# A change to a kernel

A Trainium2 kernel in raw Bass. Each change is traced through the code before it is run; then its result is given, and at the end why.

## The inputs

From the reference program:

~~~python
D_MODEL = 1024
BATCH = 1
SEQ = 512
DEPTH = 2
CHUNK = 64
N_MIXERS = 2
RET_HEADS = 4
RET_DK = D_MODEL // RET_HEADS
RET_DV = 2 * RET_DK
RET_QK = RET_HEADS * RET_DK
RET_VW = RET_HEADS * RET_DV
ROPE_BASE = 10000.0
ATT_HEADS = 16
ATT_DH = D_MODEL // ATT_HEADS
PAST_CHUNKS = 8
BAND_PAST = PAST_CHUNKS * CHUNK
BAND = (PAST_CHUNKS + 1) * CHUNK
MAX_REL = 256
REL_TABLE = MAX_REL + CHUNK
D_FF = 4 * D_MODEL
EPS = 1e-6
DEPTH_2 = 1
HEAD_DIM = 64
A_HEADS = 4
B_HEADS = 4
C_HEADS = 8
C_KV_HEADS = 2
A_W = A_HEADS * HEAD_DIM
B_W = B_HEADS * HEAD_DIM
C_QW = C_HEADS * HEAD_DIM
C_KVW = C_KV_HEADS * HEAD_DIM
N_BRANCH = 3
IN_SIZES = (A_W, A_W, A_W, B_W, B_W, B_W, B_HEADS, C_QW, C_KVW, C_KVW, D_MODEL, D_MODEL, D_MODEL)
IN_COLS = sum(IN_SIZES)
MOBA_BLOCK = 256
MOBA_TOPK = 3
Q_BLOCK = 128
WINDOW = 128
NUM_BUCKETS = 32
MAX_DISTANCE = 4096
D_FF_2 = 2816
CONV_WIDTH = 3
NEG = -1e30
SCALE = HEAD_DIM ** -0.5
_drawn_inputs = setup_inputs
def setup_inputs(seed=0):
    out = dict(first_inputs(seed))
    for name, value in second_inputs(seed + 1).items():
        if name != "x":
            out[name + "_2"] = value
    return out
def setup_inputs(seed=0):
    import zlib
    import numpy as np
    out = dict(_drawn_inputs(seed))
    spreads = {}
    factors = {'ret_gn_g': 4.621,
     'att_rel_bias': 23.024,
     'b_f_2': 22.136,
     'sinks_2': 7.701,
     'conv_b_2': 4.025,
     'mlp_norm_g': 4.037,
     'ln1_2': 3.106,
     'ln2_2': 3.851}
    for name, (base, spread) in spreads.items():
        noise = np.random.default_rng([zlib.crc32(name.encode()), seed]).standard_normal(out[name].shape)
        drawn = base * np.exp(spread * noise) if base else spread * noise
        out[name] = __import__('jax').numpy.asarray(drawn.astype(out[name].dtype))
    for name, factor in factors.items():
        out[name] = (out[name] * factor).astype(out[name].dtype)
    return out
~~~

## The kernel

This version passes the check below. Parts that the changes do not touch are left out, as marked.

~~~python
from contextlib import ExitStack
import numpy as np
import concourse.bass as bass
from concourse import mybir
F32 = mybir.dt.float32
F32R = mybir.dt.float32r
ALU = mybir.AluOpType
ACT = mybir.ActivationFunctionType
P = 128
S = 512
D = 1024
KT = D // P
TT = S // P
# ... lines 14 to 19 left out
RH, RK, RV, CH = 4, 256, 512, 64
# ... lines 21 to 23 left out
HEAD, WINDOW = 64, 128
FF2 = 2816
PAIRS = FF2 // P
GROUPS = [6, 6, 6, 4]
SCALE = HEAD ** -0.5
# ... lines 29 to 34 left out
C_CW = C_GN + RH * RV // P
C_CB = C_CW + 3 * 2 * PAIRS
# ... lines 37 to 44 left out
N_UNITS = U_RET + U_MLP + U_ATT + U_MLP + U_HEADS + U_MERGE + U_WO + U_GLU
P_AT, P_W = [0, 128, 384, 768], [128, 256, 384, 512]
# ... lines 47 to 56 stand in the diff
    def __init__(self, b, a=0, i=None):
        self.b, self.a, self.i = b, a, i
    def __add__(self, n):
        return Lin(self.b + n, self.a, self.i)
    def __sub__(self, n):
        return self + -n
    def __mul__(self, n):
        return Lin(self.b * n, self.a * n, self.i)
    def __floordiv__(self, n):
        assert self.a % n == 0
        return Lin(self.b // n, self.a // n, self.i)
    def __mod__(self, n):
        assert self.a % n == 0
        return self.b % n
    def val(self):
        if not self.a or self.i is None:
            return self.b
        x = self.i if self.a == 1 else self.i * self.a
        return x + self.b if self.b else x
    def fold(self, m):
        return Lin(self.b % m, self.a, self.i)
    def positive(self):
        return self.b > 0 or bool(self.a)
def lin(x):
    return x if isinstance(x, Lin) else Lin(x)
def holder(sem):
    k = [0]
    def hold(eng, *waits):
        counts = [lin(count).val() for _, count in waits]
        counts = [c if isinstance(c, int) else eng.to_reg(c) for c in counts]
        if any(not isinstance(c, int) for c in counts):
            k[0] = k[0] % 16 + 1
            eng.wait_ge(sem, k[0])
        for (of, count), c in zip(waits, counts):
            assert lin(count).b > 0 or not lin(count).a
            if lin(count).positive():
                eng.wait_ge(of, c)
# ... lines 94 to 105 left out
    def step(self, pe=1, t=1):
        self.u, self.pe, self.t = self.u + 1, self.pe + pe, self.t + t
def wait(eng, sem, count):
    count = lin(count)
    assert count.b > 0 or not count.a, count.b
    if count.positive():
        eng.wait_ge(sem, count.val())
def build(nc, stream, x_t, cols, wf, f_bias, sinks, rel_pad, rel_2, c_rope, c_decay, c_sq, c_tri, c_sel,
          c_onehot, c_masked, out):
    strips = nc.dram_tensor("bias_strips", (12, P, STRIP), F32, kind="Internal").ap()
    with ExitStack() as ctx:
        def sb(name, shape, dt=F32):
            return ctx.enter_context(nc.sbuf_tensor(name, shape, dt))
        def sem(name):
            return ctx.enter_context(nc.semaphore(name))
        raw = sb("raw", [P, RING, UNIT])
        h = sb("h", [P, KT, S])
        rbc = sb("rbc", [P, S])
# ... lines 124 to 126 left out
        arena = sb("arena", [P, 17 * S])
# ... lines 128 to 142 left out
        banks = [ctx.enter_context(nc.psum_tensor(f"bank{n}", [P, S], F32)) for n in range(8)]
        def f_at(tile, n=1):
            return arena[:, tile * S:(tile + n) * S]
        def r_at(tile, n=1):
            return arena_r[:, tile * S:(tile + n) * S]
        def f32(ap):
            return ap.bitcast(F32)
# ... lines 150 to 152 left out
        ms, sd, rcol = small[:, 0, 0:4], small[:, 1, 0:4], small[:, 2, 0:4]
# ... lines 154 to 182 left out
        products_done = sem("products_done")
        tile_read = sem("tile_read")
# ... lines 185 to 231 left out
        class Heads:
            def __init__(self, n):
                self.scores = sem(f"{n}_scores")
# ... lines 235 to 238 left out
                self.probs = sem(f"{n}_probs")
                self.turned = sem(f"{n}_turned")
# ... lines 241 to 246 stand in the diff
                self.bias = [sem(f"{n}_bias0"), sem(f"{n}_bias1")]
        att = Heads("att")
        hyb = Heads("hyb")
        att_v = sem("att_v")
# ... lines 251 to 256 stand in the diff
        wf_h = sem("wf_h")
        wf_l = sem("wf_l")
# ... lines 259 to 309 left out
        af = [f_at(5), f_at(6)]
        bias = [f_at(7), f_at(8)]
        vf = arena[:, 9 * S:17 * S].rearrange("p (a t d) -> p a t d", a=8, t=TT)
        of = [f_at(9 + n) for n in range(KT)]
        sq2 = [f_at(9 + n) for n in range(4)]
        acc2 = f_at(13)
        def pair_tile(pair, a=0, b=P):
            if not pair.a:
                return arena[a:b, (9 + pair.b) * S:(10 + pair.b) * S]
# ... lines 319 to 334 stand in the diff
        ol = [r_at(8 + n) for n in range(KT)]
        gf = [f_at(n) for n in range(3)]
# ... lines 337 to 339 left out
        mg_h = [r_at(16 + n) for n in range(KT)]
        mg_l = [r_at(24 + n) for n in range(5)] + [r_at(n) for n in range(3)]
# ... lines 342 to 348 left out
        def _(sp):
# ... lines 350 to 367 left out
        def _(pe):
            at = Place()
            def mm3(dst, left, right, start, stop, check=True):
                (lh, ll), (rh, rl) = left, right
                kw = {} if check else {"skip_group_check": True}
                pe.matmul(dst, lh, rh, start=start, stop=False, **kw)
                pe.matmul(dst, lh, rl, start=False, stop=False, **kw)
                return pe.matmul(dst, ll, rh, start=False, stop=stop, **kw)
# ... lines 376 to 504 left out
            def mlp(q, n, base):
# ... lines 506 to 509 left out
                with pe.Fori(0, 3) as i:
                    at.enter(i, 16, 16, 16)
                    proj(us, first=[(u_lo, Lin(base, 8, i))])
                    for _ in range(7):
                        proj(us)
                    for _ in range(8):
                        proj()
                    at.leave(3)
                proj(us, first=[(u_lo, base + 24)])
# ... lines 519 to 526 stand in the diff
                    places = [(2, 0), (4, 0), (2, 128), (3, 0)]
                for t, (b, o) in enumerate(places):
# ... lines 529 to 536 stand in the diff
                m.then_inc(sm.scores, 1)
# ... lines 538 to 546 stand in the diff
                        m = pe.transpose(banks[b][:, o + (t - j) * P:o + (t - j) * P + P],
                                         pf[par][:, src:src + P], ident[:, :])
                m.then_inc(sm.turned, 1)
            def weigh(sm, hd, values, kind):
# ... lines 551 to 567 stand in the diff
                    proj()
                if half is not None:
                    two_tiles(attended, (xl_ready, 24) if half == 0 else None)
# ... lines 571 to 602 stand in the diff
            def spread_first():
# ... lines 604 to 611 left out
            for k in range(KT):
                m = mm3(banks[2][0:4, :], (wf_hi[:, k, :], wf_lo[:, k, :]), (x_hi[:, k, :], x_lo[:, k, :]),
                        k == 0, k == KT - 1)
            m.then_inc(f_done, 1)
            wait(pe, tile_read, at.t)
            pe.wait_ge(h_normed, KT)
# ... lines 618 to 627 stand in the diff
                if s == 1:
                    pe.wait_ge(cum_row, 1)
                if s >= 1:
                    hd = s - 1
                    turn(hyb, Lin(hd), hd % 2, "causal" if hd < 8 else "window")
                if s in HYB_UNITS or s in GATE_STEPS:
                    proj()
                if s == -1:
                    pe.wait_ge(f_row_ready, 1)
                    for t in range(TT):
# ... lines 638 to 644 stand in the diff
                              start=True, stop=True).then_inc(cum_bc, 1)
# ... lines 646 to 658 stand in the diff
                    for t in range(TT):
                        m = pe.matmul(banks[5][0:4, t * P:S], flog[:, 4 * t:4 * t + 4], tri_sb[:, 0:S - t * P],
                                      start=(t == 0), stop=(t == TT - 1))
                    m.then_inc(cum_done, 1)
            wait(pe, tile_read, at.t)
# ... lines 664 to 667 left out
            def branches(c):
# ... lines 669 to 675 left out
                m.then_inc(products_done, 1)
# ... lines 677 to 691 left out
            def down(g):
                first_pair = sum(GROUPS[:g])
# ... lines 694 to 718 left out
        def _(act):
            hold = holder(xh_ready)
            at = Place()
            next_split_made = [False]
            def split(ahead=LEAD):
                if next_split_made[0]:
                    next_split_made[0] = False
                    return
                u = at.u + ahead
                if u.a == 0 and u.b >= N_UNITS:
                    return
                wait(act, raw_landed[u % RING], (u // RING + 1) * 16)
                wait(act, products_done, at.pe)
                act.activation(w_hi[:, u % RING, :], raw[:, u % RING, :], ACT.Copy).then_inc(hi_ready, 1)
# ... lines 733 to 858 left out
            def mlp_up(base):
                for j in range(KT):
                    split()
                    at.step()
                    wait(act, u_ready, lin(base) + (j + 1))
                    act.activation(uh[j], uf[j % 2], ACT.Copy).then_inc(u_hi, 1)
# ... lines 865 to 877 left out
            def exps(sm, hd, par, window=False):
                hold(act, (sm.negmax, hd + 1))
                for t in range(TT):
                    a, w = (CP_AT[t], CP_W[t]) if window else (P_AT[t], P_W[t])
                    act.activation(pf[par][:, a:a + w], pf[par][:, a:a + w], ACT.Exp, bias=nm[par][:, t:t + 1],
# ... lines 883 to 907 stand in the diff
                    split()
# ... lines 909 to 930 stand in the diff
                    at.step(1, 0)
                wait(act, products_done, at.pe)
                for t in range(TT):
# ... lines 934 to 952 stand in the diff
            act.wait_ge(gains_made, 1)
# ... lines 954 to 976 stand in the diff
                if s in HYB_UNITS or s in GATE_STEPS:
                    split()
                    at.step()
                if 0 <= s < 16:
                    if s >= 8:
                        par = s % 2
                        act.wait_ge(hyb.negmax, s + 1)
# ... lines 984 to 992 stand in the diff
                if s == 0:
# ... lines 994 to 996 left out
                    act.activation(cum_sb, banks[5][0:4, :], ACT.Copy, scale=-1.0).then_inc(cum_row, 1)
                if s >= 1:
# ... lines 999 to 1006 stand in the diff
            act.wait_ge(hyb.o, 16)
            def merged_hi(c):
                wait(act, merged, c + 1)
                act.activation(mg_h[c.b] if not c.a else arena_r[:, bass.ds((c * S + 16 * S).val(), S)],
                               mf_at(c), ACT.Copy).then_inc(xh_ready, 1)
            split()
            at.step(1, 0)
            for j in range(KT):
                act.activation(oh[j], of[j], ACT.Copy).then_inc(o_hi, 1)
            for c in range(2):
                split()
                at.step(1, 0)
                wait(act, tile_read, at.t)
# ... lines 1020 to 1046 left out
            def his(pair):
                tile = (pair - 1).fold(12)
                hold(act, (s_ready, pair + 1))
                act.activation(sh_all[:, bass.ds(tile.val(), 1), :].rearrange("p a n -> p (a n)"), sf[pair.b % 2],
                               ACT.Copy).then_inc(s_hi, 1)
            def glu_pair(pair, first=False):
                for n in range(2):
# ... lines 1054 to 1057 left out
                    act.activation(cy[2 * (pair.b % 2) + n], cz[2 * (pair.b % 2) + n][:, 2:S + 2], ACT.Identity,
                                   scale=col(k + (C_CW + 2 * 2 * PAIRS)), bias=col(k + C_CB)).then_inc(conv_0, 1)
# ... lines 1060 to 1085 left out
        def _(dve):
            hold = holder(xh_ready)
            at = Place()
            next_split_made = [False]
            def split(ahead=LEAD):
                if next_split_made[0]:
                    next_split_made[0] = False
                    return
                u = at.u + ahead
                if u.a == 0 and u.b >= N_UNITS:
                    return
                wait(dve, hi_ready, u + 1)
                s = u % RING
                dve.tensor_tensor(w_lo[:, s, :], raw[:, s, :], f32(w_hi[:, s, :]), ALU.subtract).then_inc(lo_ready, 1)
# ... lines 1100 to 1261 left out
            def mlp_up(base):
                for j in range(KT):
                    split()
                    at.step()
                    scaled(zf[j % 2]).then_inc(tile_read, 1)
                    wait(dve, tile_read, at.t)
                    dve.scalar_tensor_tensor(uf[j % 2], zf[j % 2], 0.0, zf[j % 2], ALU.max, ALU.mult)\
                        .then_inc(u_ready, 1)
                    wait(dve, u_hi, lin(base) + (j + 1))
                    dve.tensor_tensor(ul[j], uf[j % 2], f32(uh[j]), ALU.subtract).then_inc(u_lo, 1)
# ... lines 1272 to 1285 left out
            def maxima(sm, hd, par, n_bias, kind, sink=None):
                hold(dve, (sm.scores, hd + 1), *([n_bias] if n_bias is not None else []))
                window = kind == "window"
                places = [(2, 0), (2, 128), (3, 0), (3, 256)] if window else [(2, 0), (4, 0), (2, 128), (3, 0)]
                for t, (b, o) in enumerate(places):
# ... lines 1291 to 1297 left out
                    dve.tensor_tensor_reduce(pf[par][:, a:a + w], banks[b][:, o:o + w], bt, 1.0, LOWEST,
                                             ALU.add, ALU.max, mx[par][:, t:t + 1]).then_inc(sm.biased, 1)
                wait(dve, sm.biased, hd * 4 + 4)
                if sink is None:
                    dve.tensor_scalar(nm[par], mx[par], -1.0, None, ALU.mult).then_inc(sm.negmax, 1)
                else:
# ... lines 1304 to 1310 stand in the diff
                    dve.tensor_tensor(pt_l[:, a:a + w], banks[b][:, o:o + w], f32(pt_h[:, a:a + w]),
                                      ALU.subtract).then_inc(sm.turned_lo, 1)
# ... lines 1313 to 1375 stand in the diff
            last_tiles(5, C_BOTH, 1)
            rms(BOTH)
# ... lines 1378 to 1387 stand in the diff
                if kk == 1:
                    dve.wait_ge(first_spread, 1)
                if kk:
                    for j in range(3 * kk - 3, min(3 * kk, KT)):
                        dve.scalar_tensor_tensor(h[:, j, :], h[:, j, :], col(C_FIN + j), banks[3][:, :],
# ... lines 1393 to 1400 stand in the diff
            dve.tensor_scalar(nsink, sink_b, -1.0, None, ALU.mult).then_inc(sink_ready, 1)
            split()
            at.step()
            scaled(hc_f).then_inc(tile_read, 1)
# ... lines 1405 to 1411 stand in the diff
                    if 4 <= s < 8:
# ... lines 1413 to 1415 left out
                    maxima(hyb, Lin(s), s % 2, (hyb.bias[s % 2], BIAS_COUNT[s]) if BIAS_COUNT[s] else None, kind,
                           None if s < 8 else SINK_OF[s - 8])
                if s == 0:
                    dve.wait_ge(f_act, 1)
                    dve.tensor_scalar(fe, fe, 1.0, None, ALU.add).then_inc(f_step, 1)
# ... lines 1421 to 1426 left out
                if 0 <= s < 8:
                    inverse(hyb, Lin(s), s % 2)
                elif 8 <= s < 16:
                    dve.wait_ge(hyb.exp, 4 * s + 4)
                    dve.wait_ge(sink_exp, s - 7)
# ... lines 1432 to 1444 stand in the diff
                                      banks[6][:, 0:16].rearrange("p (t a) -> p t a", t=TT),
                                      fb_b.unsqueeze(1).broadcast_to([P, TT, 4]), ALU.add).then_inc(f_step, 1)
                    dve.wait_ge(f_step, 1)
                    dve.scalar_tensor_tensor(fn, fl, -1.0, fl, ALU.mult, ALU.min).then_inc(f_step, 1)
                if s == 0:
                    dve.wait_ge(f_act, 2)
                    dve.wait_ge(f_step, 4)
                    dve.tensor_tensor(flog, fl, fn, ALU.subtract).then_inc(f_step, 1)
            def merged_lo(c):
                wait(dve, xh_ready, c + (48 + 1))
                if c.a:
                    hi, lo = (arena_r[:, bass.ds((c * S + n * S).val(), S)] for n in (16, 24))
                else:
                    hi, lo = mg_h[c.b], mg_l[c.b]
                dve.tensor_tensor(lo, mf_at(c), f32(hi), ALU.subtract).then_inc(xl_ready, 1)
            def gates(c, between=None):
                for g, b in enumerate((0, 1, 5)):
                    split()
                    at.step(1, 0)
                    wait(dve, products_done, at.pe)
                    dve.tensor_tensor(gf[g], banks[b][:, :], rbc[:, :], ALU.mult).then_inc(gate_read, 1)
                    if between:
                        between(g)
            def branches(c, gate):
                split()
                at.step(1, 0)
                wait(dve, products_done, at.pe)
                wait(dve, merged, c)
                for g in range(3):
                    wait(dve, gate_sig, c * 3 + (g + 1))
                    dve.tensor_tensor(mt[g], banks[2 + g][:, :], gate[g], ALU.mult).then_inc(branch_read, 1)
                wait(dve, branch_read, c * 3 + 3)
                dve.tensor_tensor(mt[3], mt[0], mt[1], ALU.add).then_inc(merge_a, 1)
                wait(dve, merge_a, c + 1)
                dve.tensor_tensor(mf_at(c), mt[3], mt[2], ALU.add).then_inc(merged, 1)
            def o_los(g):
                for j in range(4 * g, min(4 * g + 4, KT)):
                    wait(dve, o_hi, j + 1)
                    dve.tensor_tensor(ol[j], of[j], f32(oh[j]), ALU.subtract).then_inc(o_lo, 1)
# ... lines 1484 to 1506 left out
            def taps(pair, n):
                par = pair.b % 2
# ... lines 1509 to 1514 left out
            def product(pair):
                par = pair.b % 2
# ... lines 1517 to 1567 left out
        def _(pool):
            hold = holder(xh_ready)
# ... lines 1570 to 1671 left out
def rope_tables():
    half = RK // 2
# ... lines 1674 to 1720 left out
    for hd in range(RH):
        for at in (hd * RK, hd * RK + P, D + hd * RK, D + hd * RK + P):
# ... lines 1723 to 1826 left out
~~~

## The check

Each version is built for the chip and then run in the instruction-level simulator with its race detector on. The run must end, and the outputs must be finite and agree with the reference within bounds. A version can fail by a data race, a semaphore race, a deadlock, NaN or inf, wrong values, a read of memory that it has not written, or a refusal by the build. The simulator fills memory that was never written with NaN and refuses most reads of bytes that still belong to an earlier tile.

## Change 1, to the kernel above

~~~diff
--- before.py
+++ after.py
@@ -47,10 +47,14 @@
 T_AT, T_W = [0, 512, 896, 1152], [512, 384, 256, 128]
 CP_AT, CP_W = [0, 128, 384, 640], [128, 256, 256, 256]
 CT_AT, CT_W = [0, 256, 512, 768], [256, 256, 256, 128]
-HYB_UNITS = {-1: (2, (1, 0)), 0: (3, (1, 1)), 1: (4, (0, 0)), 2: (5, (0, 1)), 3: (6, (1, 0)), 4: (7, (1, 1)),
-             5: (8, (0, 0)), 6: (9, (0, 1)), 7: (10, (1, 0)), 9: (11, (0, 0)), 11: (12, (1, 0))}
+TURNED = [(5, 0), (6, 0), (7, 0), (6, 384)]
+TURNED_WINDOW = [(5, 0), (5, 256), (6, 0), (6, 256)]
+HYB_UNITS = {-1: 0, 0: 1, 1: 0, 2: 1, 3: 0, 4: 1, 5: 0, 6: 1, 7: 0, 9: 0, 11: 0}
+QK_OF = [4, 4, 4, 4, 4, 2, 2, 2]
+QK_LO = [0, 4, 8, 12, 16, 20, 22, 24]
+QK_HI_OF = [6, 6, 6, 6, 6, 2, 2, 2]
+QK_HI = [0, 6, 12, 18, 24, 30, 32, 34]
 GATE_STEPS = {8: 0, 10: 1, 12: 2, 13: 3, 14: 4, 15: 5}
-HYB_TILES = [2, 4, 6, 8, 10, 11, 12, 13]
 SINK_OF = [j + 4 * half for j in range(4) for half in range(2)]
 BIAS_COUNT = [16, 16, 32, 32, None, None, None, None] + [48 + 16 * (n // 2) for n in range(8)]
 class Lin:
@@ -241,6 +245,7 @@
                 self.turned_hi = sem(f"{n}_turned_hi")
                 self.turned_lo = sem(f"{n}_turned_lo")
                 self.pv = sem(f"{n}_pv")
+                self.o_part = sem(f"{n}_o_part")
                 self.o = sem(f"{n}_o")
                 self.qk_hi = sem(f"{n}_qk_hi")
                 self.qk_lo = sem(f"{n}_qk_lo")
@@ -251,6 +256,7 @@
         bias_masked = sem("bias_masked")
         stage_hi = sem("stage_hi")
         stage_lo = sem("stage_lo")
+        zeroed = sem("zeroed")
         hyb_vh = sem("hyb_vh")
         hyb_vl = sem("hyb_vl")
         hc_turned = sem("hc_turned")
@@ -319,16 +325,20 @@
             return arena[a:b, bass.ds((pair * S + 9 * S).val(), S)]
         def mf_at(c):
             return mf[:, c.b, :] if not c.a else arena[:, bass.ds((c * S + 9 * S).val(), S)]
-        ah = [[r_at(2 * n + m) for m in range(2)] for n in range(2)]
-        al = [[r_at(4 + 2 * n + m) for m in range(2)] for n in range(2)]
+        q_st, kh_st, kl_st = [r_at(0), r_at(1)], [r_at(2), r_at(3)], [r_at(4), r_at(5)]
         pt_h, pt_l = arena_r[:, 8 * S:8 * S + 1280], arena_r[:, 8 * S + 1280:8 * S + 2560]
-        vs_h, vs_l = r_at(13), r_at(14)
+        vs = r_at(13, 2).rearrange("p (t n) -> p t n", t=TT)
         ao_h = [r_at(15 + n) for n in range(KT)]
-        ao_l = [r_at(23 + n) for n in range(6)] + [r_at(n) for n in range(2)]
-        hv_h = [r_at(13 + n) for n in range(4)]
-        hv_l = [r_at(17 + n) for n in range(4)]
+        ao_l = [r_at(23 + n) for n in range(6)] + [r_at(6 + n) for n in range(2)]
+        hv = [r_at(13 + 2 * n, 2).rearrange("p (a n) -> p a n", a=4) for n in range(TT)]
         hc_f = f_at(6)
-        hc_h, hc_l = r_at(21), r_at(22)
+        hc = r_at(21, 2).rearrange("p (a n) -> p a n", a=4)
+        def two_heads(ap):
+            return ap.rearrange("p (a d) -> p a d", d=HEAD)
+        def value_hi(tile):
+            return tile.rearrange("p a (h k d) -> p (a h) k d", h=2, k=2)[:, :, 0, :]
+        def value_lo(tile):
+            return tile.rearrange("p a (h k d) -> p (a h) k d", h=2, k=2)[:, :, 1, :]
         f_row = arena[0:4, 13 * S:14 * S]
         tri_sb, cum_sb, sel_sb = f_at(16), arena[0:4, 15 * S:16 * S], arena[0:4, 14 * S:15 * S]
         oh = [r_at(n) for n in range(KT)]
@@ -519,8 +529,7 @@
                 for _ in range(7):
                     proj(us)
             mlp(1, 1, 0)
-            def scores(sm, hd, q, k, half, kind):
-                lo, hi = HEAD * half, HEAD * half + HEAD
+            def scores(sm, hd, half, kind):
                 if kind == "window":
                     places = [(2, 0), (2, 128), (3, 0), (3, 256)]
                 else:
@@ -529,8 +538,10 @@
                     w = (CP_W if kind == "window" else P_W)[t]
                     k0 = (t + 1) * P - w
                     dst = banks[b][:, o:o + w]
-                    m = mm3(dst, (q[0][lo:hi, t * P:t * P + P], q[1][lo:hi, t * P:t * P + P]),
-                        (k[0][lo:hi, k0:k0 + w], k[1][lo:hi, k0:k0 + w]), True, kind != "key", False)
+                    q = q_st[half][:, t * P:t * P + P]
+                    pe.matmul(dst, q, kh_st[half][:, k0:k0 + w], start=True, stop=False, skip_group_check=True)
+                    m = pe.matmul(dst, q, kl_st[half][:, k0:k0 + w], start=False, stop=kind != "key",
+                                  skip_group_check=True)
                     if kind == "key":
                         m = pe.matmul(dst[:, w - P:w], sqr[:, 0, :], sqr[:, 2, :],
                                       start=False, stop=True, skip_group_check=True)
@@ -538,9 +549,11 @@
             def turn(sm, hd, par, kind):
                 window = kind == "window"
                 wait(pe, sm.probs, hd * 4 + 4)
-                wait(pe, sm.o, hd)
-                places = [(5, 0), (5, 256), (6, 0), (6, 256)] if window else [(5, 0), (6, 0), (7, 0), (6, 384)]
-                for j, (b, o) in enumerate(places):
+                places = TURNED_WINDOW if window else TURNED
+                for j in (0, 1, 3, 2):
+                    b, o = places[j]
+                    if b == 7:
+                        wait(pe, sm.o, hd)
                     for t in range(j, min(j + 2, TT) if window else TT):
                         k0 = 0 if not window else (t + 1) * P - CP_W[t]
                         src = (CP_AT if window else P_AT)[t] + j * P - k0
@@ -551,17 +564,20 @@
                 window = kind == "window"
                 ta, tw = (CT_AT, CT_W) if window else (T_AT, T_W)
                 wait(pe, sm.turned_lo, hd * 4 + 4)
+                wait(pe, sm.o, hd)
                 for j in range(TT):
-                    m = mm3(banks[7][:, j * P:j * P + tw[j]], values(j),
-                            (pt_h[:, ta[j]:ta[j] + tw[j]], pt_l[:, ta[j]:ta[j] + tw[j]]),
-                            j == 0, j == TT - 1, False)
+                    dst = banks[7][:, j * P:j * P + tw[j]]
+                    pe.matmul(dst, values(j), pt_h[:, ta[j]:ta[j] + tw[j]], start=j == 0, stop=False,
+                              skip_group_check=True)
+                    m = pe.matmul(dst, values(j), pt_l[:, ta[j]:ta[j] + tw[j]], start=False, stop=j == TT - 1,
+                                  skip_group_check=True)
                 m.then_inc(sm.pv, 1)
-            def staged(j):
-                return vs_h[:, j * P:j * P + P], vs_l[:, j * P:j * P + P]
+            def staged(half):
+                return lambda j: vs[:, j, half * P:half * P + P]
             def attended(k):
                 return ao_h[k], ao_l[k]
             def att_step(s, par, unit=True, late=True, early=True, half=None):
-                head_par, pair_par = par
+                head_par = par
                 if late:
                     turn(att, s - 1, head_par, "chunk")
                 if unit:
@@ -571,32 +587,32 @@
                 if late:
                     if head_par == 0:
                         wait(pe, stage_lo, (s + 1) // 2)
-                    weigh(att, s - 1, staged, "chunk")
+                    weigh(att, s - 1, staged(head_par), "chunk")
                 if early:
-                    wait(pe, att.qk_lo, s + (3 - head_par))
+                    wait(pe, att.qk_lo, s * 2 + 4)
                     wait(pe, att.biased, (s + 1) * 4)
                     if s.b == -1:
                         pe.wait_ge(masks_ready, 1)
                         pe.wait_ge(squares_landed, 16)
                         pe.wait_ge(att_v, 8)
-                    k_of = (ah[pair_par][1], al[pair_par][1])
-                    scores(att, s + 1, (ah[pair_par][0], al[pair_par][0]), k_of, head_par, "chunk")
+                        pe.wait_ge(zeroed, 2)
+                    scores(att, s + 1, head_par, "chunk")
             proj(first=[(xl_ready, 16)], hooks={7: lambda: mean_square(2)})
             proj(hooks={4: lambda: spread_rms(2)})
             for c in range(2):
                 for kk in range(4):
                     token_major(kk, banks_read=(att_v, 0) if c and kk == 0 else None)
-            att_step(Lin(-1), (0, 0), late=False)
-            att_step(Lin(0), (1, 0), late=False)
+            att_step(Lin(-1), 0, late=False)
+            att_step(Lin(0), 1, late=False)
             for j in range(4):
-                att_step(Lin(1 + j), (j % 2, (1 + j // 2) % 2))
+                att_step(Lin(1 + j), j % 2)
             with pe.Fori(0, 2) as i:
                 at.enter(i, 4, 4, 4)
                 for j in range(4):
-                    att_step(Lin(5 + j, 4, i), (j % 2, (1 + j // 2) % 2))
+                    att_step(Lin(5 + j, 4, i), j % 2)
                 at.leave(2)
             for s in range(13, 17):
-                att_step(Lin(s), ((s + 1) % 2, (s + 1) // 2 % 2), unit=False, early=s < 15, half=s - 13)
+                att_step(Lin(s), (s + 1) % 2, unit=False, early=s < 15, half=s - 13)
             for n in range(4):
                 two_tiles(lambda k: attended(4 + k), (xl_ready, 28) if n == 0 else None)
             mlp(4, 3, 32)
@@ -618,10 +634,10 @@
             for t in range(TT):
                 m = pe.transpose(banks[3][:, t * P:t * P + P], hc_f[:, t * P:t * P + P], ident[:, :])
             m.then_inc(hc_turned, 1)
-            def hyb_values(p):
+            def hyb_values(p, half):
                 if p < 4:
-                    return lambda j: (hv_h[j][:, p * P:p * P + P], hv_l[j][:, p * P:p * P + P])
-                return lambda j: (hc_h[:, j * P:j * P + P], hc_l[:, j * P:j * P + P])
+                    return lambda j: hv[j][:, p, half * P:half * P + P]
+                return lambda j: hc[:, j, half * P:half * P + P]
             for s in range(-1, 17):
                 if 4 <= s < 8:
                     pe.wait_ge(cum_bias, s - 3)
@@ -638,7 +654,7 @@
                         m = pe.transpose(banks[6][:, 4 * t:4 * t + 4], f_row[:, t * P:t * P + P], ident[0:4, 0:4])
                     m.then_inc(f_done, 1)
                 if s >= 1:
-                    weigh(hyb, Lin(hd), hyb_values(hd // 2), "causal" if hd < 8 else "window")
+                    weigh(hyb, Lin(hd), hyb_values(hd // 2, hd % 2), "causal" if hd < 8 else "window")
                 if 4 <= s + 1 < 8:
                     wait(pe, hyb.turned_lo, 4 * s)
                     pe.matmul(banks[5][:, :], sel_sb[:, (s - 3) * P:(s - 2) * P], cum_sb[:, :],
@@ -646,13 +662,12 @@
                 if s < 15:
                     hd = s + 1
                     p = hd // 2
-                    wait(pe, hyb.qk_lo, HYB_TILES[p])
+                    wait(pe, hyb.qk_lo, QK_LO[p] + QK_OF[p] * (hd % 2 + 1) // 2)
                     wait(pe, hyb.biased, 4 * hd)
                     if hd == 0:
                         pe.wait_ge(hyb_vl, 5)
-                    kp = p % 2 if p < 4 else 0
-                    scores(hyb, hd, (ah[p % 2][0], al[p % 2][0]), (ah[kp][1], al[kp][1]), hd % 2,
-                           "relative" if hd < 4 else "key" if hd < 8 else "window")
+                        pe.wait_ge(zeroed, 4)
+                    scores(hyb, hd, hd % 2, "relative" if hd < 4 else "key" if hd < 8 else "window")
                 if s == 0:
                     pe.wait_ge(f_step, 5)
                     pe.wait_ge(tri_landed, 32)
@@ -883,25 +898,32 @@
                                    accum_out=sums[par][:, t:t + 1]).then_inc(sm.exp, 1)
             def turned_his(sm, hd, window=False):
                 wait(act, sm.turned, hd + 1)
-                places = [(5, 0), (5, 256), (6, 0), (6, 256)] if window else [(5, 0), (6, 0), (7, 0), (6, 384)]
+                places = TURNED_WINDOW if window else TURNED
                 for j, (b, o) in enumerate(places):
                     a, w = (CT_AT[j], CT_W[j]) if window else (T_AT[j], T_W[j])
                     act.activation(pt_h[:, a:a + w], banks[b][:, o:o + w], ACT.Copy).then_inc(sm.turned_hi, 1)
-            def qk_hi(sm, dst):
-                wait(act, tile_read, at.t)
-                act.activation(dst, af[0], ACT.Copy).then_inc(sm.qk_hi, 1)
+            def q_hi(sm, half):
+                a = HEAD * half
+                act.activation(q_st[half][a:a + HEAD, :], af[0][a:a + HEAD, :], ACT.Copy).then_inc(sm.qk_hi, 1)
+            def k_hi(sm, half):
+                a = HEAD * half
+                for b in (HEAD - a, a):
+                    act.activation(kh_st[half][b:b + HEAD, :], af[1][a:a + HEAD, :], ACT.Copy).then_inc(sm.qk_hi, 1)
+            def o_part(sm, dst, half):
+                lo = HEAD * half
+                act.activation(dst, banks[7][HEAD - lo:2 * HEAD - lo, :], ACT.Copy).then_inc(sm.o_part, 1)
             def out_hi(pair):
                 hold(act, (att.o, pair * 2 + 2))
                 act.activation(ao_h[pair.b] if not pair.a else arena_r[:, bass.ds((pair * S + 15 * S).val(), S)],
                                pair_tile(pair), ACT.Copy).then_inc(xh_ready, 1)
-            def att_step(s, head_par, pair_par, unit_dst=None, late=True, early=True, pair=None, half=False,
-                         ended=None):
+            def att_step(s, head_par, unit=False, late=True, early=True, pair=None, half=False, ended=None,
+                         sets=True):
                 if late:
                     if head_par == 0:
                         hold(act, (att.pv, s - 1))
-                        act.activation(vs_h, pair_tile(pair), ACT.Copy).then_inc(stage_hi, 1)
+                        act.activation(value_hi(vs), two_heads(pair_tile(pair)), ACT.Copy).then_inc(stage_hi, 1)
                     turned_his(att, s - 1)
-                if unit_dst is not None:
+                if unit:
                     split()
                     at.step()
                 if half:
@@ -909,22 +931,26 @@
                     at.step(2, 2)
                 if early:
                     exps(att, s, 1 - head_par)
-                if unit_dst is not None:
-                    qk_hi(att, unit_dst)
+                if sets:
+                    if head_par:
+                        wait(act, tile_read, at.t)
+                    q_hi(att, 1 - head_par)
+                    k_hi(att, 1 - head_par)
                 if ended is not None:
                     out_hi(ended)
                 if late:
                     lo = HEAD * head_par
                     hold(act, (att.pv, s))
-                    act.activation(pair_tile(pair, lo, lo + HEAD), banks[7][lo:lo + HEAD, :], ACT.Copy).then_inc(att.o, 1)
+                    o_part(att, pair_tile(pair, lo, lo + HEAD), head_par)
             root(2)
             keep_rms(2)
-            split()
-            at.step()
-            qk_hi(att, ah[0][0])
-            split()
-            at.step()
-            qk_hi(att, ah[0][1])
+            for _ in range(2):
+                split()
+                at.step()
+            wait(act, tile_read, at.t)
+            for n in range(2):
+                q_hi(att, n)
+                k_hi(att, n)
             for c in range(2):
                 for kk in range(4):
                     split()
@@ -934,19 +960,19 @@
                     act.activation(vf[:, 4 * c:4 * c + 4, t, :],
                                    banks[4 + t][:, :].rearrange("p (a d) -> p a d", a=4), ACT.Copy,
                                    scale=rcol[:, t:t + 1]).then_inc(att_v, 1)
-            att_step(Lin(-1), 0, 0, ah[1][0], late=False, early=False)
-            att_step(Lin(0), 1, 0, ah[1][1], late=False)
+            att_step(Lin(-1), 0, True, late=False, early=False, sets=False)
+            att_step(Lin(0), 1, True, late=False)
             for j in range(4):
-                att_step(Lin(1 + j), j % 2, None, ah[(j // 2) % 2][j % 2], pair=Lin(j // 2))
+                att_step(Lin(1 + j), j % 2, True, pair=Lin(j // 2))
             with act.Fori(0, 2) as i:
                 at.enter(i, 4, 4, 4)
                 for j in range(4):
-                    att_step(Lin(5 + j, 4, i), j % 2, None, ah[(j // 2) % 2][j % 2], pair=Lin(2 + j // 2, 2, i),
+                    att_step(Lin(5 + j, 4, i), j % 2, True, pair=Lin(2 + j // 2, 2, i),
                              ended=Lin(j // 2, 2, i) if j % 2 else None)
                 at.leave(2)
             for s in range(13, 17):
-                att_step(Lin(s), (s + 1) % 2, None, late=True, early=s < 16, pair=Lin((s - 1) // 2), half=True,
-                         ended=Lin(s - 9) if s < 16 else None)
+                att_step(Lin(s), (s + 1) % 2, early=s < 16, pair=Lin((s - 1) // 2), half=True,
+                         ended=Lin(s - 9) if s < 16 else None, sets=s == 13)
             out_hi(Lin(7))
             last_tiles(4, 3, C_MLP1, 2)
             mlp(3, 32)
@@ -954,23 +980,25 @@
             last_tiles(5, BOTH, C_BOTH, 1)
             root(BOTH)
             keep_rms(BOTH)
-            split()
-            at.step()
-            qk_hi(hyb, ah[0][0])
-            split()
-            at.step()
-            qk_hi(hyb, ah[0][1])
+            for _ in range(2):
+                split()
+                at.step()
+            wait(act, tile_read, at.t)
+            for n in range(2):
+                q_hi(hyb, n)
+                k_hi(hyb, n)
             for kk in range(4):
                 split()
                 at.step(1, 0)
             wait(act, products_done, at.pe)
             for t in range(TT):
-                act.activation(hv_h[t], banks[4 + t][:, :], ACT.Copy, scale=rcol[:, t:t + 1]).then_inc(hyb_vh, 1)
+                act.activation(value_hi(hv[t]), two_heads(banks[4 + t][:, :]), ACT.Copy, scale=rcol[:, t:t + 1])\
+                    .then_inc(hyb_vh, 1)
             act.activation(wf_hi[:, :, :], wf_raw[:, :, :], ACT.Copy).then_inc(wf_h, 1)
             split()
             at.step()
             act.wait_ge(hc_turned, 1)
-            act.activation(hc_h, banks[3][:, :], ACT.Copy).then_inc(hyb_vh, 1)
+            act.activation(value_hi(hc), two_heads(banks[3][:, :]), ACT.Copy).then_inc(hyb_vh, 1)
             for s in range(-1, 17):
                 if s >= 1:
                     turned_his(hyb, Lin(s - 1), s - 1 >= 8)
@@ -984,9 +1012,12 @@
                         act.activation(es[par], nm[par], ACT.Exp, bias=sink_b[:, SINK_OF[s - 8]:SINK_OF[s - 8] + 1])\
                             .then_inc(sink_exp, 1)
                     exps(hyb, Lin(s), s % 2, s >= 8)
-                if s in HYB_UNITS:
-                    n, dst = HYB_UNITS[s]
-                    qk_hi(hyb, ah[dst[0]][dst[1]])
+                if 0 <= s < 14:
+                    if not s % 2:
+                        wait(act, tile_read, at.t if s in HYB_UNITS else at.t - 1)
+                    q_hi(hyb, s % 2)
+                    if s < 8:
+                        k_hi(hyb, s % 2)
                 if s == -1:
                     act.wait_ge(f_step, 2)
                     act.activation(fe, fn, ACT.Exp).then_inc(f_act, 1)
@@ -999,8 +1030,7 @@
                     hd = s - 1
                     lo = HEAD * (hd % 2)
                     act.wait_ge(hyb.pv, s)
-                    act.activation(of[hd // 2][lo:lo + HEAD, :], banks[7][lo:lo + HEAD, :], ACT.Copy)\
-                        .then_inc(hyb.o, 1)
+                    o_part(hyb, of[hd // 2][lo:lo + HEAD, :], hd % 2)
                 if 4 <= s + 1 < 8:
                     act.wait_ge(cum_bc, s + 1 - 3)
                     act.activation(bias[(s + 1) % 2], banks[5][:, :], ACT.Copy).then_inc(cum_bias, 1)
@@ -1304,7 +1334,7 @@
                     dve.tensor_scalar(nm[par], mx[par], -1.0, nsink[:, sink:sink + 1], ALU.mult, ALU.min)\
                         .then_inc(sm.negmax, 1)
             def turned_los(sm, hd, window=False):
-                places = [(5, 0), (5, 256), (6, 0), (6, 256)] if window else [(5, 0), (6, 0), (7, 0), (6, 384)]
+                places = TURNED_WINDOW if window else TURNED
                 for j, (b, o) in enumerate(places):
                     a, w = (CT_AT[j], CT_W[j]) if window else (T_AT[j], T_W[j])
                     wait(dve, sm.turned_hi, hd * 4 + ((2, 2, 4, 4) if window else (1, 4, 4, 4))[j])
@@ -1313,63 +1343,97 @@
             def inverse(sm, hd, par):
                 wait(dve, sm.exp, hd * 4 + 4)
                 dve.reciprocal(rinv[par], sums[par]).then_inc(sm.rinv, 1)
-            def qk_tile(sm, n, scale, dst):
-                wait(dve, sm.qk_lo, n)
+            def qk_tile(sm, n, split_before):
+                wait(dve, sm.qk_lo, split_before)
                 wait(dve, products_done, at.pe)
-                dve.scalar_tensor_tensor(af[0], banks[(at.t - 1) % 2][:, :], scale, rbc[:, :], ALU.mult, ALU.mult)\
-                    .then_inc(tile_read, 1)
-                wait(dve, sm.qk_hi, lin(n) + 1)
-                dve.tensor_tensor(dst[1], af[0], f32(dst[0]), ALU.subtract).then_inc(sm.qk_lo, 1)
+                dve.scalar_tensor_tensor(af[n], banks[(at.t - 1) % 2][:, :], (SCALE, 1.0)[n], rbc[:, :],
+                                         ALU.mult, ALU.mult).then_inc(tile_read, 1)
+            def q_lo(sm, half, hi_before):
+                a, b = HEAD * half, HEAD - HEAD * half
+                wait(dve, sm.qk_hi, hi_before + 1)
+                dve.tensor_tensor(q_st[half][b:b + HEAD, :], af[0][a:a + HEAD, :], f32(q_st[half][a:a + HEAD, :]),
+                                  ALU.subtract).then_inc(sm.qk_lo, 1)
+            def k_lo(sm, half, hi_before):
+                a = HEAD * half
+                wait(dve, sm.qk_hi, hi_before + 3)
+                dve.tensor_tensor(kl_st[half][a:a + HEAD, :], af[1][a:a + HEAD, :], f32(kh_st[half][a:a + HEAD, :]),
+                                  ALU.subtract).then_inc(sm.qk_lo, 1)
+            def zero_rows(n):
+                wait(dve, products_done, at.pe)
+                dve.memset(f32(kl_st[0])[HEAD:P, :], 0.0).then_inc(zeroed, 1)
+                dve.memset(f32(kl_st[1])[0:HEAD, :], 0.0).then_inc(zeroed, 1)
+            def o_sum(sm, dst, half):
+                lo = HEAD * half
+                dve.tensor_tensor(dst, banks[7][lo:lo + HEAD, :], dst, ALU.add).then_inc(sm.o, 1)
             def out_lo(pair):
                 wait(dve, xh_ready, pair + (24 + 1))
                 hi, lo = (ao_h[pair.b], ao_l[pair.b]) if not pair.a else (
                     arena_r[:, bass.ds((pair * S + n * S).val(), S)] for n in (15, 23))
                 dve.tensor_tensor(lo, pair_tile(pair), f32(hi), ALU.subtract).then_inc(xl_ready, 1)
-            def att_step(s, head_par, unit=None, late=True, early=True, pair=None, half=None, ended=None):
+            def att_step(s, head_par, unit=False, late=True, early=True, pair=None, half=None, ended=None,
+                         sets=True):
                 if early:
                     hd = s
                     maxima(att, hd, 1 - head_par, (bias_masked, hd + 1), "rel")
                 if late:
                     if head_par == 0:
                         wait(dve, stage_hi, (s + 1) // 2)
-                        dve.tensor_tensor(vs_l, pair_tile(pair), f32(vs_h), ALU.subtract).then_inc(stage_lo, 1)
+                        dve.tensor_tensor(value_lo(vs), two_heads(pair_tile(pair)), f32(value_hi(vs)),
+                                          ALU.subtract).then_inc(stage_lo, 1)
                     turned_los(att, s - 1)
-                if unit is not None or half is not None:
+                if unit or half is not None:
                     split()
                 if early:
                     inverse(att, s, 1 - head_par)
+                if sets and not head_par:
+                    q_lo(att, 1, s * 3 + 6)
+                    k_lo(att, 1, s * 3 + 6)
                 if half is not None:
                     at.u = at.u + 1
                     for c in range(2):
                         at.pe, at.t = at.pe + 1, at.t + 1
                         add_tile(2 * half + c)
-                if unit is not None:
+                if unit:
                     at.step()
-                    qk_tile(att, s + 3, SCALE if unit[1] == 0 else 1.0, (ah[unit[0]][unit[1]], al[unit[0]][unit[1]]))
+                    qk_tile(att, head_par, s * 2 + (4 - 2 * head_par))
+                if sets and head_par:
+                    q_lo(att, 0, s * 3 + 6)
+                    k_lo(att, 0, s * 3 + 6)
                 if ended is not None:
                     out_lo(ended)
+                if late:
+                    lo = HEAD * head_par
+                    hold(dve, (att.o_part, s))
+                    o_sum(att, pair_tile(pair, lo, lo + HEAD), head_par)
+            def first_pair(sm, n):
+                for k in range(2):
+                    split()
+                    at.step()
+                    qk_tile(sm, k, 0)
+                    if k == 0:
+                        zero_rows(n)
+                for half in range(2):
+                    q_lo(sm, half, 3 * half)
+                    k_lo(sm, half, 3 * half)
             rms(2)
             dve.wait_ge(rbc_ready, 3)
-            for n in range(2):
-                split()
-                at.step()
-                qk_tile(att, n, (SCALE, 1.0)[n], (ah[0][n], al[0][n]))
+            first_pair(att, 0)
             for _ in range(8):
                 split()
                 at.step(1, 0)
-            att_step(Lin(-1), 0, (1, 0), late=False, early=False)
-            att_step(Lin(0), 1, (1, 1), late=False)
+            att_step(Lin(-1), 0, True, late=False, early=False, sets=False)
+            att_step(Lin(0), 1, True, late=False)
             for j in range(4):
-                att_step(Lin(1 + j), j % 2, ((j // 2) % 2, j % 2), pair=Lin(j // 2))
+                att_step(Lin(1 + j), j % 2, True, pair=Lin(j // 2))
             with dve.Fori(0, 2) as i:
                 at.enter(i, 4, 4, 4)
                 for j in range(4):
-                    att_step(Lin(5 + j, 4, i), j % 2, ((j // 2) % 2, j % 2), pair=Lin(2 + j // 2, 2, i),
+                    att_step(Lin(5 + j, 4, i), j % 2, True, pair=Lin(2 + j // 2, 2, i),
                              ended=Lin(j // 2, 2, i) if j % 2 else None)
                 at.leave(2)
             for s in range(13, 17):
-                att_step(Lin(s), (s + 1) % 2, None, early=s < 16, pair=Lin((s - 1) // 2), half=s - 13,
-                         ended=Lin(s - 9) if s < 16 else None)
+                att_step(Lin(s), (s + 1) % 2, early=s < 16, pair=Lin((s - 1) // 2), half=s - 13,
+                         ended=Lin(s - 9) if s < 16 else None, sets=s == 13)
             out_lo(Lin(7))
             last_tiles(4, C_MLP1, 2)
             mlp(3, 32)
@@ -1378,10 +1442,7 @@
             dve.wait_ge(rbc_ready, BOTH + 1)
             dve.wait_ge(r_first_ready, 1)
             make_diag(r_first).then_inc(first_diag, 1)
-            for n in range(2):
-                split()
-                at.step()
-                qk_tile(hyb, n, (SCALE, 1.0)[n], (ah[0][n], al[0][n]))
+            first_pair(hyb, 1)
             for kk in range(4):
                 split()
                 at.step(1, 0)
@@ -1393,8 +1454,8 @@
                                                  ALU.mult, ALU.mult).then_inc(h_normed, 1)
             for t in range(TT):
                 wait(dve, hyb_vh, t + 1)
-                dve.scalar_tensor_tensor(hv_l[t], banks[4 + t][:, :], rcol[:, t:t + 1], f32(hv_h[t]),
-                                         ALU.mult, ALU.subtract).then_inc(hyb_vl, 1)
+                dve.scalar_tensor_tensor(value_lo(hv[t]), two_heads(banks[4 + t][:, :]), rcol[:, t:t + 1],
+                                         f32(value_hi(hv[t])), ALU.mult, ALU.subtract).then_inc(hyb_vl, 1)
             dve.wait_ge(wf_h, 1)
             dve.tensor_tensor(wf_lo[:, :, :], wf_raw[:, :, :], f32(wf_hi[:, :, :]), ALU.subtract).then_inc(wf_l, 1)
             dve.wait_ge(small_in, 48)
@@ -1405,7 +1466,8 @@
             dve.wait_ge(f_done, 1)
             dve.tensor_tensor(f_row, banks[2][0:4, :], rbc[0:4, :], ALU.mult).then_inc(f_row_ready, 1)
             dve.wait_ge(hyb_vh, 5)
-            dve.tensor_tensor(hc_l, banks[3][:, :], f32(hc_h), ALU.subtract).then_inc(hyb_vl, 1)
+            dve.tensor_tensor(value_lo(hc), two_heads(banks[3][:, :]), f32(value_hi(hc)), ALU.subtract)\
+                .then_inc(hyb_vl, 1)
             for s in range(-1, 17):
                 if 0 <= s < 16:
                     kind = "rel" if s < 4 else "key" if s < 8 else "window"
@@ -1432,13 +1494,25 @@
                     dve.tensor_tensor(sums2[s % 2], sums[s % 2], es[s % 2], ALU.add).then_inc(sink_sum, 1)
                     dve.wait_ge(sink_sum, s - 7)
                     dve.reciprocal(rinv[s % 2], sums2[s % 2]).then_inc(hyb.rinv, 1)
+                p = s // 2 + 1
+                if 0 <= s < 14 and s % 2:
+                    q_lo(hyb, 1, QK_HI[p] + QK_HI_OF[p] // 2)
+                    if p < 5:
+                        k_lo(hyb, 1, QK_HI[p] + QK_HI_OF[p] // 2)
                 if s in HYB_UNITS:
-                    n, (a, b) = HYB_UNITS[s]
                     at.step()
-                    qk_tile(hyb, n, SCALE if b == 0 else 1.0, (ah[a][b], al[a][b]))
+                    qk_tile(hyb, HYB_UNITS[s], QK_LO[(s + 3) // 2])
+                if 0 <= s < 14 and not s % 2:
+                    q_lo(hyb, 0, QK_HI[p])
+                    if p < 5:
+                        k_lo(hyb, 0, QK_HI[p])
                 if s in GATE_STEPS:
                     at.step()
                     scaled(gate_0[GATE_STEPS[s]]).then_inc(tile_read, 1)
+                if s >= 1:
+                    lo = HEAD * ((s - 1) % 2)
+                    dve.wait_ge(hyb.o_part, s)
+                    o_sum(hyb, of[(s - 1) // 2][lo:lo + HEAD, :], (s - 1) % 2)
                 if s == -1:
                     dve.wait_ge(f_done, 2)
                     dve.tensor_tensor(fl.rearrange("p (t a) -> p t a", t=TT),
~~~

### Trace

1. Hunks in order.
- Constants: `HYB_UNITS` maps step to 0 (q) or 1 (k). `TURNED` places and the count tables `QK_OF`, `QK_LO`, `QK_HI_OF`, `QK_HI` are new.
- New semaphores: `o_part` per Heads, and `zeroed`.
- Buffers: `q_st` r0-1, `kh_st` r2-3, `kl_st` r4-5, `vs` r13-14, `hv` r13-20, `hc` r21-22; `ao_l[6:8]` moves to r6-7.
- PE: two matmuls per score and per value block; the bank 7 order in `turn`; new waits on `qk_lo`, `o`, `zeroed`.
- ACT: `q_hi`, `k_hi`, `o_part`, changed tile waits, interleaved value copies.
- DVE: `q_lo`, `k_lo`, `zero_rows`, `o_sum`; `qk_tile` now fills `af[0]` or `af[1]`.

2. Score algebra. For half 0, `q_st[0]` rows 0-63 hold q_hi. `q_lo` has a=0, b=64, so rows 64-127 hold q_lo. `k_hi` writes k_hi to both 64-row parts. `k_lo` fills rows 0-63 of `kl_st[0]`, and `memset` zeroes rows 64-127. The sum is qh·kh + ql·kh + qh·kl, the same three terms as `mm3`. Half 1 mirrors it, with `kl_st[1]` zeroed in rows 0-63.

3. Value algebra. `vs` is [P, 4, 256], and 256 splits as (h, k, d) = 2·2·64. The (a h) group merges because 256 = 2·128. `two_heads(pair_tile)` is 8·64 in (t, h) order, which matches. `staged(half)` picks [vh | vl] of one head, so bank 7 rows 0-63 hold vh·p and rows 64-127 hold vl·p. `o_part` for half 0 copies rows 64-127 to dst rows 0-63, and `o_sum` adds bank rows 0-63. Half 1 copies rows 0-63 and adds rows 64-127. `hv[t]` is indexed (pair, half). `hc` gives kv head = half, consistent with `SINK_OF`. Algebra holds.

4. Attention counts. `first_pair` waits `qk_hi` 1, 3, 4, 6, and ACT posts q,k,k,q,k,k. At s=0, DVE passes 6 and waits 7 and 9; at s=1 it waits 10 and 12, against 3 more posts each step. At s=13, 45 gives 46 and 48, and the total is 16·3 = 48. PE waits `s * 2 + 4`: 2 for head 0, 4 for head 1, 32 for head 15 at s=14. The last set is at s=13 and makes 32.

5. Does `q_hi` overwrite `q_st` while PE reads it? At s=0 ACT writes half 0 for head 2. `exps(att, s, ...)` came first and holds `negmax` 1, which DVE posts after `scores` 1. The same chain covers each later head, and `kh_st`. `kl_st` and the q_lo rows wait on `qk_hi` behind it. Closed.

6. Are `af[0]` and `af[1]` overwritten early? At s=1 `qk_tile(att, 0, 6)` writes `af[0]`. DVE's own `q_lo(1)` already waited `qk_hi` 10, so both ACT reads are done. The `qk_lo` wait of 6 does not cover DVE's own read 7, but that is a write after a read on one in-order queue. `uf` in `mlp_up` shows the same form, and the skill's VectorE page says the next op starts after the pipe empties when held. An unheld op still streams behind the earlier reads. `af[1]` at s=2 comes after `k_lo(1)` waited 12. RAW back to DVE goes through ACT, which at odd head_par does `wait(act, tile_read, at.t)`.

7. Hybrid counts. ACT posts 6 per pair for p=0..4, then 2, reaching 30, 32, 34, 36. DVE at s=8 waits 31 and at s=9 waits 32; at s=13 it waits 36. PE for head 10 waits 21, and for head 15 waits 24+2=26. `qk_tile` waits at s=-1, 1, 7, 9, 11 are 4, 8, 20, 22, 24, each already posted in DVE order, since the odd-step `q_lo(1)` precedes it. ACT at s=8, 10, 12 waits `at.t - 1`, the q tile of step 7, 9, 11, so the gate tile, scaled after `q_lo`, makes no cycle.

8. `hc_f` and `af[1]` are both f6. `scaled(hc_f)` follows `k_lo(1)`, which waited all six ACT posts. The next `af[1]` write, at s=0, follows `dve.wait_ge(hyb_vh, 5)`, and ACT posts the fifth after `hc_turned`. The PE read is therefore finished. Whether `gate_0` touches f5, now live until s=13, is in lines left out.

9. Bank 7. PE `weigh` has `wait(pe, sm.o, hd)` and `turned_lo`. ACT `o_part` waits `pv`, DVE waits `o_part`, and `o` is posted only by DVE's `o_sum`. No two engines overlap there. In `turn` the wait stands before b==7, which is j=2, visited last; the final transpose carries `turned`.

10. The wait on `o` no longer guards banks 5 and 6. Their last readers are `turned_his` and `turned_los` of the previous head, and `weigh` waited `turned_lo` hd·4+4 before this. For hybrid bank 5, `cum_row` at s=1 and `cum_bias` at s=4..7 precede `turn`. Bank 6 at s=1 follows PE's `f_step` 5. `pt_h` is rewritten only after `turned`, behind the earlier `weigh`. Closed by those waits.

11. Deadlock search. At step s, DVE `q_lo(1)` waits ACT after `exps`, which needs `maxima` and no DVE work later in that step. `o_sum` waits `o_part`, which waits PE `weigh(s-1)`; that needs `turned_los` and `stage_lo`, both earlier on DVE, and `o` s-1 from the previous step. PE `scores(s+1)` needs the sets of step s-1. At s=13, `add_tile` waits products that PE makes before `weigh`. At s=0 the later `f_act` 2 wait comes after `q_lo(0)`, and ACT posts it after `q_hi`. `out_hi` at s=12 needs `o` 8, posted long before. No cycle.

12. Output tiles. `o_part` overwrites `pair_tile`; DVE's `value_lo(vs)` read it before `stage_lo`, then PE, then `pv`. `vs` is rewritten after `pv` s-1: at s=3 both heads 0 and 1 are done. Dynamic `out_lo` covers pairs 0..3 only, so the move of `ao_l[6:8]` stays off the register path. Tiles r6-7 are free of q/k now, where r0-1 would be live until head 15.

13. Memory start state. The zero rows are written once per phase, after `products_done` of the first unit, hence behind earlier MLP reads. PE waits `zeroed` 2 and 4. The 0.0 is written through `f32(...)` into float32r storage; the Trainium skill does not say this is refused.

14. Legality. `q_lo` and `k_lo` take two SBUF inputs at the same start partition. `o_sum` has one PSUM input. Shifts are by 64 partitions, on legal starts. Three semaphores are added in total; the whole count is not printed.

15. Forecast. No fault was found. The riskiest new access is DVE's `o_sum` on bank 7 and on the shared dst, closed by `hold(dve, (att.o_part, s))` with `wait(pe, sm.o, hd)`. Residual risk lies in the left-out `gate_0` tiles and builder rules. The version should pass.

Verdict before the run: it passes the check (chance of passing: 82 in 100).

### Result

The version failed with a data race.

~~~text
RaceCondition: Single-core race (core 0)
WRITE(arena) without proper synchronization with prior op READ(arena) which is DVE instruction #537, but this WRITE is only synchronized with DVE instructions through #529.
Prior Instruction I-10467 : DVE TensorTensor wait:S[att_qk_hi]>=10 out=[dt.float32r@arena_r_set+512:[[14848, 64], [1, 512]]] in=[dt.float32@arena_set+559616:[[8704, 64], [1, 512]], dt.float32@arena_r_set+950784:[[14848, 64], [1, 512]]] op=AluOpType.subtract  update:S[att_qk_lo]++1
Current Instruction I-10472 : DVE TensorScalarPtr wait:S[products_done]>=157 out=[dt.float32@arena_set+2560:[[8704, 128], [1, 512]]] in=[dt.float32@bank0_set:[[512, 128], [1, 512]], 0.125, dt.float32@rbc_set:[[512, 128], [1, 512]]] op0=AluOpType.mult reverse0=False op1=AluOpType.mult reverse1=False apply_transpose=False is_tensor_scalar_addr=False is_scalar_tensor_tensor=True is_tensor_tensor_scan=False negate_second_output=False  update:S[tile_read]++1
~~~

## Trying a fix

The current write is `qk_tile` at attention step s=1 filling `af[0]`; it waits for `products_done` 157. The prior read is `q_lo(att, 1, ...)` of that step, identified by its `qk_hi` wait of 10. `first_pair` posts `qk_lo` 1 to 4, s=0 posts 5 and 6, and this read posts 7. The change's `s * 2 + (4 - 2 * head_par)` asks only for 6. Step 6 saw the gap and wrongly trusted queue order. For `af[0]` at odd s the count must include the step's own two splits, `s * 2 + 6`; for `af[1]` at even s, `s * 2 + 4` includes the previous step's. The hybrid table already does so. `scaled(hc_f)` likewise rewrites tile 6 after `k_lo` with no printed `qk_lo` wait, so it needs 4.

~~~diff
--- before.py
+++ after.py
@@ -1396,5 +1396,5 @@
                 if unit:
                     at.step()
-                    qk_tile(att, head_par, s * 2 + (4 - 2 * head_par))
+                    qk_tile(att, head_par, s * 2 + (6 - 2 * head_par))
                 if sets and head_par:
                     q_lo(att, 0, s * 3 + 6)
@@ -1463,4 +1463,5 @@
             split()
             at.step()
+            dve.wait_ge(hyb.qk_lo, 4)
             scaled(hc_f).then_inc(tile_read, 1)
             dve.wait_ge(f_done, 1)
~~~

The attention waits become 4, 4, 8, 8, 12 and so on, each equal to what DVE has already posted when it reaches the tile, so the last reads of both tiles are covered and no deadlock arises. The `Lin` form keeps its step of 8 per loop turn. The wait for 4 before `hc_f` follows all four splits of `first_pair`. The remaining risk is a fault hidden so far in the hybrid phase, such as the left-out `gate_0` tiles. Chance of passing: 77 in 100.

The patched version passed the check.

The run confirms that the patched waits satisfy the race detector; the patched version was not run on a chip. The first edit orders the reported pair, but "must include the step's own two splits" asks too much: post 7 is the last read of `af[0]`, and post 8 reads `af[1]`. The `hc_f` wait's "needs 4" guesses that the left-out lines give no order. That hunk may be redundant. Nothing of the change is undone.

## Why change 1 failed

The deciding rule comes from the message: queue order on DVE does not count as synchronization for a write after DVE's own read, so a wait, directly or through another chain, or an explicit drain has to reach that read. Here none did: the printed wait stopped at 6 and the message finds order only through #529. Before the change each tile had one split, and `wait(dve, sm.qk_lo, n)` in `qk_tile` covered all n earlier reads of `af[0]`.

On a chip the order probably holds anyway. `k_lo` in between starts its SBUF inputs and output at partition 64, and `qk_tile` starts them at 0. By the Trainium skill's VectorE page (a model), such an instruction is held until every earlier Vector instruction has finished. The repair therefore mainly satisfies the checker. Chip behaviour: not run.

The trace in hindsight. Step 6 met the pair and dismissed it: "The `qk_lo` wait of 6 does not cover DVE's own read 7, but that is a write after a read on one in-order queue." That DVE queue order satisfies the race detector was assumed. The printed code argued otherwise: the changed hybrid call at s=1 waits `QK_LO[2]` = 8 after the same 4+2+2 posts.

The appeal to `uf` in `mlp_up` did not show that the form is free of other ordering. The held rule was cited there without being computed; computing it would have addressed the chip, but not the check. The sentence on `af[1]` at s=2 showed only ACT's reads done: its wait was also 6, where `k_lo` at s=1 makes post 8. Another chain probably orders that one: `inverse` waits `exp` 12, and ACT makes those posts after `negmax` 3, which DVE posts in `maxima` at s=2, behind that `k_lo`. Step 4 counted the posts correctly but never set them against the waits in `qk_tile`.

To carry over. When one split read of a shared staging tile becomes several, recount the semaphore value in the wait before the tile's next write so that it reaches the last read, unless another chain already orders that read before the write. The race detector asks for this even when reader and writer are both on the Vector engine. A sibling path with the same post count gives the number to compare.
